# A change to a kernel

A Trainium2 kernel in raw Bass. Each change is traced through the code before it is run; then its result is given, and at the end why.

## The inputs

From the reference program:

~~~python
D_MODEL = 1024
BATCH = 1
SEQ = 256
DEPTH = 2
HEAD_DIM = 64
MOBA_HEADS = 8
MOBA_BLOCK = 256
MOBA_TOPK = 3
SB_HEADS = 8
MLA_HEADS = 8
MLA_Q_LORA = 256
MLA_KV_LORA = 128
MLA_NOPE = 64
MLA_ROPE = 32
MLA_V = 64
MLA_QK = MLA_NOPE + MLA_ROPE
ROPE_THETA = 500000.0
PARTIAL_ROT = HEAD_DIM // 4
Q_BLOCK = 128
D_FF = 2816
N_BRANCH = 3
BRANCH_W = 512
N_SUB = 3
EPS = 1e-6
MOBA_W = MOBA_HEADS * HEAD_DIM
SB_W = SB_HEADS * HEAD_DIM
SPLIT_1 = 3 * MOBA_W
SPLIT_2 = SPLIT_1 + 3 * SB_W
SPLIT_3 = SPLIT_2 + MLA_Q_LORA
SPLIT_4 = SPLIT_3 + MLA_KV_LORA
SPLIT_5 = SPLIT_4 + MLA_ROPE
N_IN = SPLIT_5 + N_BRANCH * D_MODEL
ROPE_THETA_2 = 10000.0
NORM_EPS = 1e-6
BIG = 1e9
NSA_HEADS = 8
NSA_KV_GROUPS = 2
NSA_HEADS_PER_GROUP = NSA_HEADS // NSA_KV_GROUPS
CMP_BLOCK = 32
CMP_STRIDE = 16
CMP_HIDDEN = 256
SLC_BLOCK = 64
SLC_TOPK = 16
WINDOW = 512
NSA_WIDTH = NSA_HEADS * HEAD_DIM
NSA_KV_WIDTH = NSA_KV_GROUPS * HEAD_DIM
DIFF_HEADS = 4
DIFF_QK_WIDTH = DIFF_HEADS * 2 * HEAD_DIM
def setup_inputs(seed=0):
    out = dict(first_inputs(seed))
    for name, value in second_inputs(seed + 1).items():
        if name != "x":
            out[name + "_2"] = value
    return out
def setup_inputs(seed=0):
    import zlib
    import numpy as np
    out = dict(_drawn_inputs(seed))
    spreads = {}
    factors = {'mla_q_norm': 4.281,
     'cmp_pos_k_2': 25.289,
     'cmp_k_w2_2': 2.675,
     'cmp_pos_v_2': 5.178,
     'diff_lq1_2': 4.712,
     'diff_lk1_2': 8.0,
     'diff_lq2_2': 3.483,
     'diff_lk2_2': 8.0,
     'diff_subln_2': 4.208,
     'sgu_norm_2': 8.0,
     'b_merge_2': 8.0,
     'sgu_b_2': 3.443,
     'ffn_norm_2': 2.92}
    for name, (base, spread) in spreads.items():
        noise = np.random.default_rng([zlib.crc32(name.encode()), seed]).standard_normal(out[name].shape)
        drawn = base * np.exp(spread * noise) if base else spread * noise
        out[name] = __import__('jax').numpy.asarray(drawn.astype(out[name].dtype))
    for name, factor in factors.items():
        out[name] = (out[name] * factor).astype(out[name].dtype)
    return out
~~~

## The kernel

This version passes the check below. Parts that the changes do not touch are left out, as marked.

~~~python
import math
from collections import Counter
from contextlib import ExitStack, contextmanager
import numpy as np
import concourse.bass as bass
from concourse import mybir
F32 = mybir.dt.float32
F32R = mybir.dt.float32r
I32 = mybir.dt.int32
ALU = mybir.AluOpType
ACT = mybir.ActivationFunctionType
AX = mybir.AxisListType
P = 128
S = 256
D = 1024
KD = D // P
DEPTH = 2
# ... lines 18 to 21 left out
TW = 2048
RING = 3
# ... lines 24 to 26 left out
MLA_QK = MLA_NOPE + MLA_ROPE
C_CMP, N_CMP = 32, (S - 32) // 16 + 1
# ... lines 29 to 66 left out
LAYER1 = {
    "a_ready": 22, "ada_full0": 36, "ada_full1": 36, "ada_used": 72, "arg_ready": 8, "e_ready": 16, "fills":
    37, "g_chunks": 22, "gates": 12, "gt_ready": 2, "gu_free": 22, "gb_ready": 22, "ga_ready": 22, "ub_ready": 22, "ua_ready": 22, "h_ready": 27, "hh_ready": 27, "hi_ready":
    105, "kr_ready": 1, "l_ready": 8, "lo_ready": 105, "m_free": 6, "merges": 6, "mh_ready": 2, "ml_ready": 2,
# ... lines 71 to 77 stand in the diff
    "ct_ready": 1, "cx_ready": 1, "e_ready": 24, "fills": 32, "g_chunks": 11, "gates": 12, "gh_pre": 1,
    "gh_ready": 1, "gl_ready": 1, "gu_free": 11, "gb_ready": 11, "ga_ready": 11, "ub_ready": 11, "ua_ready": 11, "h_ready": 16, "hh_ready": 16, "hi_ready": 75, "hx_ready": 2,
    "lam_exp": 1, "lam_pre": 1, "lo_ready": 75, "m_free": 6, "merges": 6, "mh_ready": 2, "mix_done": 1,
# ... lines 81 to 87 stand in the diff
            "raw_full2": 2, "sil_ready": 2, "tile_used": 6}
ADA_BESIDE_1 = {"ada_used": 6, "ada_full0": 3, "ada_full1": 3}
# ... lines 90 to 99 left out
    def counts(self, name):
        self.n[name] += 1
        return self.sems[name], UNIT.get(name, 1)
    def next(self, name, k=1):
        self.n[name] += k
        return self.sems[name], self.value(name, self.n[name])
# ... lines 106 to 110 left out
        before = Counter(self.n)
# ... lines 112 to 120 left out
def build(nc, w, ada, xin, cin, posin, const_in, block1_in, par1_in, block2_in, norms2_in, out):
    ctx = ExitStack()
    with ctx:
# ... lines 124 to 126 left out
        whi = sb("whi", [RING, TW], F32R)
        wlo = sb("wlo", [RING, TW], F32R)
        x = sb("x", [KD, S])
        hx = sb("hx", [2, KD, S], F32R)
        hhi, hlo = hx[:, 0, :, :], hx[:, 1, :, :]
# ... lines 132 to 144 left out
        rstd = sb("rstd", [2, S])
# ... lines 146 to 168 left out
        ps = ctx.enter_context(nc.psum_tensor("ps", [P, 8, 512], F32))
        def c(name, rows=P):
            a, b = CONSTS[name]
            return const[0:rows, a:b]
# ... lines 173 to 181 left out
        sq = set_a[:, 0:8, :]
        tmp = set_a[:, 8:16, :]
        ident = c("ident")
        acc = ps[:, 0:4, :].rearrange("p b (c s) -> p (b c) s", c=2)
# ... lines 186 to 192 stand in the diff
                 "yhi_ready", "y_ready",
                 "z_ready", "zm_ready", "l_ready", "sp_ready", "r_ready", "arg_ready", "w_ready",
# ... lines 195 to 275 left out
        def _(sp):
# ... lines 277 to 291 left out
            sp.dma_start(out, tmp).then_inc(s_out, 16)
            sp.wait_ge(s_out, 16)
        @block.tensor
        def _(pe):
            T = Tally(pe, sems)
            mm = nc.tensor.matmul
            free6 = [None]
            fresh_h = [False]
            def blocks(out_ap, pairs, start=True, stop=True, skip=False):
                last = None
                for i, (sh, sl, mh, ml) in enumerate(pairs):
                    first, end = i == 0, i == len(pairs) - 1
                    mm(out_ap, sh, mh, start=start and first, stop=False, skip_group_check=skip)
                    mm(out_ap, sh, ml, start=False, stop=False, skip_group_check=skip)
                    last = mm(out_ap, sl, mh, start=False, stop=stop and end, skip_group_check=skip)
                return last
# ... lines 308 to 311 left out
            def wait_bank6():
                if free6[0]:
                    pe.wait_ge(*T.nth(*free6[0]))
            def open_fill():
                k = T.n["fills"]
                T.n["fills"] += 1
                if k >= 2:
# ... lines 319 to 333 stand in the diff
                                    hhi[:, k, :], hlo[:, k, :]) for k in range(nk)])
                return last
            def tokens(bank, slot):
                for t in range(2):
                    last = blocks(ps[:, bank, t * S:(t + 1) * S],
                                  [(hhi[:, k, t * P:(t + 1) * P], hlo[:, k, t * P:(t + 1) * P],
                                    whi[:, slot, k * S:(k + 1) * S], wlo[:, slot, k * S:(k + 1) * S])
                                   for k in range(KD)])
                return last
            def project(kind):
                slot = tile()
                bank = open_fill()
# ... lines 346 to 356 stand in the diff
            def rotate(perm, src, out_ap):
# ... lines 358 to 361 left out
                mm(out_ap, perm, src, start=True, stop=True).then_inc(*T.counts("rot_ready"))
# ... lines 363 to 367 left out
            def scores(ins, u):
                k = T.n["s_ready"]
                if u >= 2:
                    pe.wait_ge(*T.nth("sm_ready", k - 1))
# ... lines 372 to 375 left out
            def turn(ins, u):
# ... lines 377 to 385 left out
                last.then_inc(*T.counts("t_ready"))
            def weigh(ins, u, before=None):
                per = ins.pair_units
                if u % per == 0:
                    k = T.n["pairs"]
                    T.n["pairs"] += 1
                    if k >= 1:
                        pe.wait_ge(*T.nth("y_ready", k))
# ... lines 394 to 421 left out
            def sticks(beside):
                for s in range(HEADS + 3):
# ... lines 424 to 443 left out
                    if s >= 3:
                        u = s - 3
                        if u % 2 == 0:
                            k = T.n["pairs"]
                            T.n["pairs"] += 1
                            if k >= 1:
                                pe.wait_ge(*T.nth("y_ready", k))
                        pe.wait_ge(*T.next("w_ready"))
# ... lines 452 to 459 left out
            def merge_branch(n):
# ... lines 461 to 470 left out
                last.then_inc(*T.counts("tile_used"))
                free6[0] = ("m_free", T.n["merges"])
            def wait_pairs():
                pe.wait_ge(*T.nth("y_ready", T.n["pairs"]))
            def output_projection():
                for i in range(4):
                    slot = tile()
                    for j in range(2):
                        for half in range(2):
                            if i == j == 0:
                                pe.wait_ge(*T.next("ml_ready"))
                            last = blocks(acc[:, 2 * i + j, :],
                                          [(whi[:, slot, k * 256 + j * P:k * 256 + (j + 1) * P],
                                            wlo[:, slot, k * 256 + j * P:k * 256 + (j + 1) * P],
# ... lines 485 to 501 stand in the diff
                T.n["g_chunks"] += 1
                for bank, summed in ((4, "ga_ready"), (6, "ua_ready")):
# ... lines 504 to 506 left out
                    features_wide(bank, slot).then_inc(*T.counts("tile_used"))
            def down(parity, first=False, end=False):
                slot = tile()
                pe.wait_ge(*T.next("a_ready"))
                for m in range(KD):
                    last = blocks(acc[:, m, :],
                                  [(whi[:, slot, cc * D + m * P:cc * D + (m + 1) * P],
# ... lines 514 to 520 stand in the diff
                down(0, first=True)
                with T.loop((NJ - 3) // 2, FFN_BODY):
                    for parity in (1, 0):
                        gate_up()
                        down(parity)
                gate_up()
                down(1)
                down(0, end=True)
            pe.wait_ge(s_const, 16)
            pe.wait_ge(s_blk1, 32)
            mean()
# ... lines 532 to 538 stand in the diff
                for i in range(4):
                    project("features")
# ... lines 541 to 549 left out
                def beside_moba(s):
# ... lines 551 to 556 left out
                    elif s == 7:
                        slot = tile()
                        features(open_fill(), slot, width=128, chunks=1).then_inc(*T.counts("tile_used"))
# ... lines 560 to 563 left out
                def beside_sticks(s):
                    if s == 0:
                        slot = tile()
                        bank = open_fill()
                        blocks(ps[0:96, bank, 0:S], [(whi[:, slot, k * 96:(k + 1) * 96],
                                                      wlo[:, slot, k * 96:(k + 1) * 96],
                                                      hhi[:, k, :], hlo[:, k, :]) for k in range(KD)])\
                            .then_inc(*T.counts("tile_used"))
                        wait_bank6()
                        pe.wait_ge(*T.next("sq_ready", 2))
                        mm(stat[:, 0, :], c1("inv256"), sq[:, 0, :], start=True, stop=False)
                        mm(stat[:, 0, :], c1("inv256"), sq[:, 1, :], start=False, stop=True)
                        mm(stat[:, 1, :], c1("inv128"), sq[:, 2, :], start=True, stop=True)\
                            .then_inc(*T.counts("stat_ready"))
                        free6[0] = None
                    elif s == 1:
                        slot = tile()
                        wait_h(3)
                        for i in range(4):
                            bank = open_fill()
                            for j in range(2):
                                col = (2 * i + j) * MLA_QK
# ... lines 586 to 590 left out
                            last.then_inc(*T.counts("tile_used" if i == 3 else "part_ready"))
                        pe.wait_ge(*T.nth("pj_out", T.n["fills"] - 4))
                        rotate(c1("perm_mla")[64:96, 64:128], kr, ps[64:128, 6, 0:S])
                    elif s == 2:
                        slot = tile()
                        for i in range(4):
                            bank = open_fill()
                            for j in range(2):
                                col = (2 * i + j) * P
# ... lines 600 to 603 left out
                        for t in range(2):
# ... lines 605 to 610 left out
                            last.then_inc(*T.counts("tile_used" if t == 1 else "part_ready"))
# ... lines 612 to 635 left out
                for half in range(2):
                    merge_gate()
                    merge_gate()
                    if half == 0:
# ... lines 640 to 652 stand in the diff
                pe.wait_ge(s_blk2, layer * 16 + 16)
                free6[0] = None
# ... lines 655 to 661 left out
                for i in range(2):
                    slot = tile()
                    features(open_fill(), slot, chunks=1).then_inc(*T.counts("part_ready"))
                    tokens(open_fill(), slot).then_inc(*T.counts("tile_used"))
# ... lines 666 to 668 left out
                features(open_fill(), slot, width=128, chunks=1).then_inc(*T.counts("tile_used"))
# ... lines 670 to 677 left out
                for kind in range(2):
                    pe.wait_ge(*T.next("xb_ready"))
                    bank = open_fill()
                    for i in range(2):
# ... lines 682 to 687 left out
                        last.then_inc(*T.counts("tile_used"))
# ... lines 689 to 709 left out
                for h in range(HEADS):
                    a = HD * (h % 2)
                    for t in range(2):
                        col = (h - h % 2 + t) * N_CMP
# ... lines 714 to 761 left out
                for i in range(2):
                    pe.wait_ge(*T.next("sq_ready"))
                    if i:
                        pe.wait_ge(*T.nth("rstd_ready", T.n["stat_ready"]))
                    for j in range(2):
                        last = mm(stat[:, j, :], c2("inv128"), sq_od[:, 2 * i + j, :], start=True, stop=True)
                    last.then_inc(*T.counts("stat_ready"))
# ... lines 769 to 778 left out
                for n in (1, 2):
                    for half in range(2):
                        merge_gate()
                        merge_gate()
                        if n == 2 and half == 0:
# ... lines 784 to 795 stand in the diff
            A = nc.scalar.activation
            def split_high():
# ... lines 798 to 800 left out
                if k - (RING - 1) >= 1:
                    act.wait_ge(*T.nth("tile_used", k - (RING - 1)))
                A(whi[:, slot, :], raw[:, slot, :], ACT.Copy).then_inc(*T.counts("hi_ready"))
            def split_ahead():
                if T.n["hi_ready"] < T.n["tile_used"] + RING:
                    split_high()
            def tile_done(wait=True):
                split_ahead()
                if wait:
                    act.wait_ge(*T.next("tile_used"))
                else:
                    T.n["tile_used"] += 1
            def last_tile_done(more, wait):
                if more is None:
                    split_ahead()
                else:
                    with act.If(more):
                        split_ahead()
                tile_done(wait)
# ... lines 820 to 825 left out
            def squares(src, n, ready, dst=None):
                for j in range(n // 2):
                    if ready:
                        act.wait_ge(*T.next(ready))
                    A((sq if dst is None else dst)[:, 2 * j:2 * j + 2, :], src[:, 2 * j:2 * j + 2, :], ACT.Square)\
                        .then_inc(*T.counts("sq_ready"))
# ... lines 832 to 925 left out
            def merged_part(half):
                act.wait_ge(*T.nth("m_free", T.n["gates"] // 2 - 1 + half))
                A(hhi[:, 4 * half:4 * half + 4, :], merged[:, 4 * half:4 * half + 4, :], ACT.Copy, scale=0.5)\
                    .then_inc(*T.counts("mh_ready"))
            def last_merge():
                for half in range(2):
                    for k in range(3):
                        if half == 1 and k == 2:
# ... lines 934 to 943 stand in the diff
                        act.wait_ge(*T.nth("gu_free", T.n["sil_ready"]))
                    A(gate_sum, ps[:, 4:6, S:2 * S], ACT.Copy).then_inc(*T.counts("gb_ready"))
                    split_ahead()
                    act.wait_ge(*T.next("ga_ready"))
                    A(gate_sum, gate_sum, ACT.Silu).then_inc(*T.counts("sil_ready"))
                    act.wait_ge(*T.next("tile_used"))
                    A(up_sum, ps[:, 6:8, S:2 * S], ACT.Copy).then_inc(*T.counts("ub_ready"))
                gate_up()
                gate_up()
                tile_done(False)
                with T.loop((NJ - 3) // 2, FFN_BODY):
                    for _ in range(2):
                        gate_up()
                        tile_done(False)
# ... lines 958 to 964 stand in the diff
                act.dma_start(first_ada[i], ada[i]).then_inc(s_first[i // 4], 16)
# ... lines 966 to 971 left out
            squares(x, KD, "x_ready")
            root()
            split_high()
# ... lines 975 to 982 stand in the diff
                high_parts(1)
# ... lines 984 to 1002 left out
                def beside_sticks(s):
                    if s == 0:
                        A(sq[:, 0:2, :], cq_raw[:, 0:2, :], ACT.Square).then_inc(*T.counts("sq_ready"))
                        A(sq[:, 2, :], cq_raw[:, 2, :], ACT.Square).then_inc(*T.counts("sq_ready"))
# ... lines 1007 to 1009 left out
                        for i in range(3):
                            act.wait_ge(*T.next("t2_ready"))
                            A(smallhi[:, i * S:(i + 1) * S], set_a[:, 4 + i, :], ACT.Copy)\
                                .then_inc(*T.counts("hh_ready"))
# ... lines 1014 to 1034 left out
                        merge_step(s % 3, 1, s // 3)
                use_exp_tanh()
# ... lines 1037 to 1050 stand in the diff
            with T.loop(DEPTH, LAYER2) as layer:
                high_parts()
                act.wait_ge(s_blk2, layer * 16 + 16)
# ... lines 1054 to 1124 left out
                act.wait_ge(*T.next("y_ready", 8))
# ... lines 1126 to 1144 left out
                for half in range(2):
                    for k in range(3):
                        merge_step(k, 1, half)
                    if half == 0:
                        act.wait_ge(*T.next("gh_pre"))
# ... lines 1150 to 1161 stand in the diff
            T = Tally(v, sems)
            tt, ts, stt = nc.vector.tensor_tensor, nc.vector.tensor_scalar, nc.vector.scalar_tensor_tensor
            def over(ap, n, axis=1):
                shape = list(ap.shape)
                shape.insert(axis, n)
                return ap.unsqueeze(axis).broadcast_to(shape)
            def apart():
                nc.vector.memset(spare[:, :], 0.0)
                v.drain()
            def split_low():
                slot = T.n["lo_ready"] % RING
                v.wait_ge(*T.next("hi_ready"))
                tt(wlo[:, slot, :], raw[:, slot, :], whi[:, slot, :].bitcast(F32), ALU.subtract)\
                    .then_inc(*T.counts("lo_ready"))
            def tile_done(wait=True):
                if T.n["lo_ready"] < T.n["tile_used"] + RING:
                    split_low()
                if wait:
                    v.wait_ge(*T.next("tile_used"))
                else:
                    T.n["tile_used"] += 1
            def last_tile_done(more, wait):
                if more is None:
                    split_low()
                else:
                    apart()
                    with v.If(more):
                        split_low()
                tile_done(wait)
            def ada_unit(out_ap):
                slot = T.n["ada_used"] % 2
                v.wait_ge(*T.next(f"ada_full{slot}"))
                nc.vector.tensor_tensor_reduce(adat[:, slot, :], adat[:, slot, :], cact[:, :], 1.0, 0.0,
                                               ALU.mult, ALU.add, out_ap).then_inc(*T.counts("ada_used"))
            def shift_scale(s):
                v.drain()
                tt(modf[:, s, 0:16], modc[:, s, 0:16], p1("ada_b", 24 * s, 16), ALU.add)
                v.drain()
                stt(out=modf[:, s, 8:16], in0=modf[:, s, 8:16], scalar=1.0, in1=p1("norm_pre", 8 * s, 8),
                    op0=ALU.add, op1=ALU.mult)
                v.drain()
            def gate_of(s, weight):
                v.drain()
                tt(modf[:, s, 16:24], modc[:, s, 16:24], p1("ada_b", 24 * s + 16, 8), ALU.add)
                v.drain()
                stt(out=modf[:, s, 16:24], in0=modf[:, s, 16:24], scalar=1.0, in1=p1("norm_post", 8 * s, 8),
                    op0=ALU.add, op1=ALU.mult)
                if weight != 1.0:
# ... lines 1210 to 1220 stand in the diff
                root()
                for i in range(KD + 1):
                    if i < KD:
                        stt(out=tmp[:, i, :], in0=x[:, i, :], scalar=gain[:, i:i + 1], in1=rstd[:, 0, :],
                            op0=ALU.mult, op1=ALU.mult).then_inc(*T.counts("t2_ready"))
                    m = i - 1
                    if m < 0:
                        continue
                    v.wait_ge(*T.next("hh_ready"))
                    if shift is None:
                        last = tt(hlo[:, m, :], tmp[:, m, :], hhi[:, m, :].bitcast(F32), ALU.subtract)
                    else:
                        last = stt(out=hlo[:, m, :], in0=tmp[:, m, :], scalar=shift[:, m:m + 1],
# ... lines 1234 to 1255 stand in the diff
                tt(scratch, rot, sin, ALU.mult)
                v.drain()
                tt(dst, dst, scratch, ALU.add).then_inc(*T.counts("rope_done"))
                v.drain()
            rot6 = ps[:, 6, :].rearrange("p (c s) -> p c s", c=2)
            def masks(ins, u, e0):
# ... lines 1262 to 1269 left out
                last.then_inc(*T.counts("sm_ready"))
# ... lines 1271 to 1289 left out
            def pair_low(n, pair):
                v.wait_ge(*T.next("yhi_ready"))
                tt(ylo[:, n % 2, pair, :], ps[:, 3, 0:S],
                   yhi[:, n % 2, pair, :].bitcast(F32), ALU.subtract).then_inc(*T.counts("y_ready"))
# ... lines 1294 to 1309 left out
            def sticks(n, beside):
                w0 = T.n["w_ready"]
                for s in range(HEADS + 3):
# ... lines 1313 to 1324 left out
                    if 1 <= s <= HEADS:
                        u = s - 1
                        v.wait_ge(*T.next("l_ready"))
                        stt(out=bufB[:, u % 2, :], in0=bufA[:, u % 2, :], scalar=0.0, in1=bufB[:, u % 2, :],
                            op0=ALU.max, op1=ALU.add).then_inc(*T.counts("sp_ready"))
# ... lines 1330 to 1334 left out
            def merge_step(k, n, half, later=False):
# ... lines 1336 to 1348 left out
                else:
                    stt(out=gs[:, :, :], in0=gs[:, :, :], scalar=1.0, in1=branch, op0=ALU.add, op1=ALU.mult)
                    v.drain()
                    tt(m, m, gs[:, :, :], ALU.add).then_inc(*T.counts("m_free"))
# ... lines 1353 to 1361 left out
            def last_merge(beside=lambda half: None):
                for half in range(2):
# ... lines 1364 to 1367 left out
                    if half == 0:
# ... lines 1369 to 1380 stand in the diff
                    if ada_units == 3:
                        ada_unit(adac[:, i:i + 1])
                def ada(step, turn=None, count=ada_units):
                    def units():
                        for i in range(2 if ada_units == 3 else 0, count):
# ... lines 1386 to 1400 left out
                def gate_up():
# ... lines 1402 to 1404 left out
                    tt(gate_sum, gate_sum, ps[:, 4:6, 0:S], ALU.add).then_inc(*T.counts("ga_ready"))
# ... lines 1406 to 1408 left out
                    tt(up_sum, up_sum, ps[:, 6:8, 0:S], ALU.add).then_inc(*T.counts("ua_ready"))
                    v.drain()
                    v.wait_ge(*T.next("sil_ready"))
                    tt(a32, gate_sum, up_sum, ALU.mult).then_inc(*T.counts("gu_free"))
# ... lines 1413 to 1425 left out
                extra = {3: ADA_BESIDE_1, 2: ADA_BESIDE_2, 0: {}}[ada_units]
# ... lines 1427 to 1431 left out
                gate_up()
# ... lines 1433 to 1439 stand in the diff
            nc.vector.tensor_copy(posf, pos_in[:, :])
            v.drain()
            ts(ang, posf, c("invf"), None, ALU.mult)
            v.drain()
            for i, quarter in enumerate((0.25, 0.0)):
                ts(kf, ang, 1.0 / (2 * math.pi), quarter, ALU.mult, ALU.add)
# ... lines 1446 to 1463 left out
            for i in range(16):
                if i % 4 == 0:
                    v.wait_ge(s_first[i // 4], 64)
                if i == 4:
                    v.wait_ge(s_x, 16)
                    for j in range(4):
# ... lines 1470 to 1477 stand in the diff
            v.wait_ge(s_load, 16 * N_LOADS)
            cos1, sin1 = tables[:, 0, :], tables[:, 1, :]
            cosm, sinm = tables[64:96, 2, :], tables[64:96, 3, :]
            with T.loop(DEPTH, LAYER1) as layer:
                nc.vector.tensor_copy(par1[:, :], par1_all[:, bass.ds(layer * N_PAR1, N_PAR1)])
                shift_scale(0)
                ts(gate_b[:, 0:24], p1("b_gate"), 0.5, None, ALU.mult)
# ... lines 1485 to 1506 left out
                def beside_sticks(s):
                    if s == 0:
# ... lines 1509 to 1512 left out
                        for i in range(3):
                            g = p1("q_norm", i, 1) if i < 2 else p1("kv_norm")
                            stt(out=set_a[:, 4 + i, :], in0=cq_raw[:, i, :], scalar=g, in1=rstd[:, i // 2, :],
                                op0=ALU.mult, op1=ALU.mult).then_inc(*T.counts("t2_ready"))
                        v.drain()
                        for i in range(3):
                            v.wait_ge(*T.next("hh_ready"))
                            tt(smalllo[:, i * S:(i + 1) * S], set_a[:, 4 + i, :],
                               smallhi[:, i * S:(i + 1) * S].bitcast(F32), ALU.subtract)\
                                .then_inc(*T.counts("h_ready"))
# ... lines 1523 to 1541 left out
                def beside_mla(s):
                    if s < 6:
                        merge_step(s % 3, 1, s // 3)
# ... lines 1545 to 1551 stand in the diff
                add_normed(modf[:, 2, 16:24])
            v.nop().then_inc(*T.counts("block1_over"))
            v.wait_ge(*T.next("tab_ready"))
            cos2, sin2 = tables2[:, 0, :], tables2[:, 1, :]
            with T.loop(DEPTH, LAYER2) as layer:
                nc.vector.tensor_copy(norms2[:, :], norms2_all[:, bass.ds(layer * 16, 16)])
                nc.vector.tensor_copy(lam[:, 6:8], c("lam_init")[:, bass.ds(layer * 2, 2)])
                v.drain()
                normed(norms2[:, 0:8])
                v.wait_ge(s_blk2, layer * 16 + 16)
# ... lines 1562 to 1647 left out
                tt(rsum[:, 0, :], esum[:, :, 0], esum[:, :, 1], ALU.add).then_inc(*T.counts("vsum_ready"))
# ... lines 1649 to 1671 left out
                tt(set_b[:, 0:4, :], set_b[:, 0:4, :], u_act, ALU.mult).then_inc(*T.counts("gh_pre"))
                v.drain()
                for half in range(2):
                    for k in range(3):
                        merge_step(k, 1, half)
                    if half == 0:
                        v.wait_ge(*T.next("gh_ready"))
                        tt(ylo[:, 0, :, :], set_b[:, 0:4, :], yhi[:, 0, :, :].bitcast(F32), ALU.subtract)\
# ... lines 1680 to 1690 stand in the diff
                           op0=ALU.mult, op1=ALU.mult)
            last.then_inc(s_final, 1)
        @block.gpsimd
        def _(g):
            g.dma_start(par1_all[:, :], par1_in).then_inc(s_load, 16)
            g.dma_start(norms2_all[:, :], norms2_in[:, 0:16 * DEPTH]).then_inc(s_load, 16)
            g.dma_start(final_norm[:, :], norms2_in[:, 16 * DEPTH:16 * DEPTH + KD]).then_inc(s_load, 16)
# ... lines 1698 to 1737 left out
    half = HD // 2
# ... lines 1739 to 1783 left out
def weight_tiles(inp):
# ... lines 1785 to 1789 left out
    def ffn(wg, wu, wd):
        def down(j):
            put(slab(wd[256 * j:256 * j + 256], 0, D))
        for j in range(NJ):
            put(slab(wg, 256 * j))
            put(slab(wu, 256 * j))
            if j >= 1:
                down(j - 1)
        down(NJ - 1)
    def merge(gates, g0, branch, n_):
        for half in range(2):
# ... lines 1801 to 1881 left out
~~~

## The check

Each version is built for the chip and then run in the instruction-level simulator with its race detector on. The run must end, and the outputs must be finite and agree with the reference within bounds. A version can fail by a data race, a semaphore race, a deadlock, NaN or inf, wrong values, a read of memory that it has not written, or a refusal by the build. The simulator fills memory that was never written with NaN and refuses most reads of bytes that still belong to an earlier tile. The race detector takes semaphore waits and drains, with what follows from them, as order. Queue order serves between TensorE's matmuls and transposes, except in the row-tile case below; on another engine it does not order a compute instruction's write after an earlier compute instruction's read, whatever the distance. It also counts as data races, when nothing orders them, two engines on one PSUM bank and 32-partition quadrant, reads included; two matmuls from different row tiles of one tiling mode into one bank and quadrant; and two Pool instructions in which different Q7 cores both read or both write the same 16 partitions, the cores being counted from each operand's start partition. A wait on an engine's compute instruction covers its earlier compute instructions. Most reads of SBUF or PSUM bytes last written under another tensor's name are refused, padding included.

## Change 1, to the kernel above

~~~diff
--- before.py
+++ after.py
@@ -71,7 +71,7 @@
     "o_ready": 24, "p_ready": 16, "pairs": 12, "part_ready": 8, "pj_out": 37, "pt_ready": 16, "r_ready": 8,
     "raw_full0": 35, "raw_full1": 35, "raw_full2": 35, "rope_done": 9, "rot_ready": 9, "rstd_ready": 7,
     "s_ready": 16, "sil_ready": 22, "sm_ready": 16, "sp_ready": 8, "sq_ready": 26, "stat_ready": 7,
-    "sum_ready": 12, "t2_ready": 27, "t_ready": 16, "tile_used": 105, "w_ready": 8, "x_ready": 12, "y_ready":
+    "sum_ready": 9, "bank_done": 6, "t2_ready": 27, "t_ready": 16, "tile_used": 105, "w_ready": 8, "x_ready": 12, "y_ready":
     12, "yhi_ready": 12, "z_ready": 8, "zm_ready": 8}
 LAYER2 = {
     "a_ready": 11, "aux_out": 5, "aux_ready": 5, "cl_ready": 1, "cp_ready": 1, "cs_ready": 1, "ct_out": 1,
@@ -81,7 +81,7 @@
     "ml_ready": 2, "o_ready": 20, "odt_ready": 4, "oh_ready": 4, "ol_ready": 1, "p_ready": 20, "pairs": 8,
     "part_ready": 2, "pj_out": 32, "pt_ready": 20, "raw_full0": 25, "raw_full1": 25, "raw_full2": 25,
     "rope_done": 8, "rot_ready": 8, "rstd_ready": 4, "s_ready": 24, "sg_ready": 1, "sil_ready": 11,
-    "sm_ready": 24, "sq_ready": 10, "stat_ready": 4, "sum_ready": 4, "t2_ready": 16, "t_ready": 20,
+    "sm_ready": 24, "sq_ready": 10, "stat_ready": 4, "sum_ready": 6, "bank_done": 3, "t2_ready": 16, "t_ready": 20,
     "tile_used": 75, "ug_ready": 1, "vq_ready": 1, "vr_ready": 1, "vs_ready": 1, "vsum_ready": 1, "wt_ready":
     1, "x_ready": 8, "xb32_ready": 2, "xb_ready": 2, "y_ready": 8, "yhi_ready": 4}
 FFN_BODY = {"a_ready": 2, "g_chunks": 2, "gu_free": 2, "gb_ready": 2, "ga_ready": 2, "ub_ready": 2, "ua_ready": 2, "hi_ready": 6, "lo_ready": 6, "raw_full0": 2, "raw_full1": 2,
@@ -186,7 +186,7 @@
         stat = ps[:, 6, :].rearrange("p (c s) -> p c s", c=2)
         names = ["raw_full0", "raw_full1", "raw_full2", "hi_ready", "lo_ready", "tile_used",
                  "ada_full0", "ada_full1", "ada_used", "c_ready", "block1_over", "gt_ready", "first_used",
-                 "x_ready", "sq_ready", "sum_ready", "stat_ready", "t2_ready", "hh_ready", "h_ready",
+                 "x_ready", "sq_ready", "sum_ready", "bank_done", "stat_ready", "t2_ready", "hh_ready", "h_ready",
                  "sil_ready", "gu_free", "a_ready", "gb_ready", "ga_ready", "ub_ready", "ua_ready",
                  "pj_out", "rot_ready", "rope_done",
                  "s_ready", "sm_ready", "e_ready", "p_ready", "t_ready", "pt_ready", "o_ready",
@@ -319,15 +319,18 @@
                     pe.wait_ge(*T.nth("pj_out", k - 1))
                 return 4 + k % 2
             def features(bank, slot, width=256, nk=KD, chunks=2):
+                if fresh_h[0]:
+                    for k in range(KD):
+                        pe.wait_ge(*T.next("h_ready"))
+                        for i in range(chunks):
+                            col = k * width + i * P
+                            last = blocks(ps[:, bank, i * S:(i + 1) * S],
+                                          [(whi[:, slot, col:col + P], wlo[:, slot, col:col + P],
+                                            hhi[:, k, :], hlo[:, k, :])],
+                                          start=(k == 0 and i == 0), stop=(k == KD - 1), skip=True)
+                    fresh_h[0] = False
+                    return last
                 for i in range(chunks):
-                    if fresh_h[0] and i == 0:
-                        for k in range(KD):
-                            pe.wait_ge(*T.next("h_ready"))
-                            blocks(ps[:, bank, 0:S],
-                                   [(whi[:, slot, k * width:k * width + P], wlo[:, slot, k * width:k * width + P],
-                                     hhi[:, k, :], hlo[:, k, :])], start=(k == 0), stop=(k == KD - 1))
-                        fresh_h[0] = False
-                        continue
                     last = blocks(ps[:, bank, i * S:(i + 1) * S],
                                   [(whi[:, slot, k * width + i * P:k * width + (i + 1) * P],
                                     wlo[:, slot, k * width + i * P:k * width + (i + 1) * P],
@@ -346,11 +349,19 @@
                 last = features(bank, slot) if kind == "features" else tokens(bank, slot)
                 last.then_inc(*T.counts("tile_used"))
             def mean():
-                T.n["sq_ready"] += 4
-                for i in range(4):
-                    if i % 2 == 0:
-                        pe.wait_ge(*T.next("sum_ready"))
-                    last = mm(stat[:, 0, :], c("inv1024"), sq[:, i // 2 * 4 + i % 2, :], start=(i == 0), stop=(i == 3))
+                for b in range(4):
+                    pe.wait_ge(*T.next("sq_ready"))
+                    for m in (2 * b, 2 * b + 1):
+                        last = mm(stat[:, 0, :], c("inv1024"), sq[:, m, :], start=(m == 0), stop=(m == KD - 1))
+                last.then_inc(*T.counts("stat_ready"))
+            def bank_mean(b):
+                if b < 3:
+                    pe.wait_ge(*T.next("sum_ready"))
+                    mm(stat[:, 0, :], c("inv1024"), sq[:, 2 * b, :], start=(b == 0), stop=False)
+                    return
+                pe.wait_ge(*T.next("sq_ready", 4))
+                for m in (6, 7):
+                    last = mm(stat[:, 0, :], c("inv1024"), sq[:, m, :], start=False, stop=(m == 7))
                 last.then_inc(*T.counts("stat_ready"))
             def wait_h(n):
                 pe.wait_ge(*T.next("h_ready", n))
@@ -485,17 +496,23 @@
                                             hhi[:, k, :], hlo[:, k, :]) for k in range(4 * half, 4 * half + 4)],
                                           start=(half == 0), stop=(half == 1))
                     last.then_inc(*T.counts("tile_used"))
+                    if i == 2:
+                        wait_bank6()
+                        bank_mean(0)
+                for b in (1, 2, 3):
+                    bank_mean(b)
             def features_wide(bank, slot):
-                for i in range(2):
-                    for k in range(KD):
-                        if fresh_h[0] and i == 0:
-                            pe.wait_ge(*T.next("h_ready"))
-                        col = k * 256 + i * P
-                        mm(ps[:, bank + i, :].rearrange("p (a s) -> p a s", a=2), whi[:, slot, col:col + P],
-                           hx[:, :, k, :], start=(k == 0), stop=False)
-                        last = mm(ps[:, bank + i, 0:S], wlo[:, slot, col:col + P], hhi[:, k, :],
-                                  start=False, stop=(k == KD - 1))
-                    fresh_h[0] = False
+                order = [(i, k) for k in range(KD) for i in range(2)] if fresh_h[0] else \
+                    [(i, k) for i in range(2) for k in range(KD)]
+                for i, k in order:
+                    if fresh_h[0] and i == 0:
+                        pe.wait_ge(*T.next("h_ready"))
+                    col = k * 256 + i * P
+                    mm(ps[:, bank + i, :].rearrange("p (a s) -> p a s", a=2), whi[:, slot, col:col + P],
+                       hx[:, :, k, :], start=(k == 0), stop=False)
+                    last = mm(ps[:, bank + i, 0:S], wlo[:, slot, col:col + P], hhi[:, k, :],
+                              start=False, stop=(k == KD - 1))
+                fresh_h[0] = False
                 return last
             def gate_up():
                 n = T.n["g_chunks"]
@@ -514,7 +531,14 @@
                                     wlo[:, slot, cc * D + m * P:cc * D + (m + 1) * P],
                                     yhi[:, parity, cc, :], ylo[:, parity, cc, :]) for cc in range(2)],
                                   start=first and m % 2 == 0, stop=end, skip=True)
+                    if end and m in (1, 3, 5):
+                        last.then_inc(*T.counts("bank_done"))
+                    if end and m == 5:
+                        bank_mean(0)
                 last.then_inc(*T.counts("tile_used"))
+                if end:
+                    for b in (1, 2, 3):
+                        bank_mean(b)
             def ffn():
                 gate_up()
                 gate_up()
@@ -532,7 +556,6 @@
             with T.loop(DEPTH, LAYER1):
                 fresh_h[0] = True
                 ffn()
-                mean()
                 mean()
                 fresh_h[0] = True
                 free6[0] = None
@@ -640,13 +663,10 @@
                         wait_pairs()
                     merge_branch(2)
                 output_projection()
-                wait_bank6()
                 free6[0] = None
-                mean()
                 mean()
                 fresh_h[0] = True
                 ffn()
-                mean()
                 mean()
             with T.loop(DEPTH, LAYER2) as layer:
                 fresh_h[0] = True
@@ -784,12 +804,9 @@
                             pe.wait_ge(*T.next("gl_ready"))
                         merge_branch(n)
                 output_projection()
-                wait_bank6()
                 free6[0] = None
-                mean()
                 fresh_h[0] = True
                 ffn()
-                mean()
         @block.scalar
         def _(act):
             T = Tally(act, sems)
@@ -934,10 +951,16 @@
                             merged_part(0)
                         merge_step(k, 2, half)
                 merged_part(1)
-            def output_projection():
+            def bank_squares(b, plain):
+                if plain:
+                    act.wait_ge(*T.next("x_ready"))
+                A(sq[:, 2 * b:2 * b + 2, :], (x if plain else acc)[:, 2 * b:2 * b + 2, :], ACT.Square)\
+                    .then_inc(*T.counts("sq_ready"))
+            def output_projection(plain):
                 for i in range(4):
-                    tile_done(wait=(i == 3))
-            def ffn(more=None):
+                    tile_done(wait=not plain)
+                    bank_squares(i, plain)
+            def ffn(plain, more=None):
                 def gate_up():
                     tile_done()
                     if T.n["sil_ready"] >= 1:
@@ -958,7 +981,17 @@
                 gate_up()
                 use_ln_exp()
                 last_tile_done(more, False)
-                last_tile_done(more, True)
+                if more is None:
+                    split_ahead()
+                else:
+                    with act.If(more):
+                        split_ahead()
+                for b in range(4):
+                    if plain:
+                        T.n["bank_done" if b < 3 else "tile_used"] += 1
+                    else:
+                        act.wait_ge(*T.next("bank_done" if b < 3 else "tile_used"))
+                    bank_squares(b, plain)
             act.dma_start(pos_in, posin.partition_broadcast(P)).then_inc(s_pos, 16)
             act.dma_start(const[:, :], const_in).then_inc(s_const, 16)
             for i in (*range(4, 8), *range(12, 16)):
@@ -975,8 +1008,7 @@
             split_high()
             with T.loop(DEPTH, LAYER1):
                 high_parts(0)
-                ffn()
-                squares(acc, KD, None)
+                ffn(False)
                 root()
                 squares(x, KD, "x_ready")
                 root()
@@ -1037,14 +1069,12 @@
                 attend(mla, 2, beside_mla)
                 last_merge()
                 use_ln_exp()
-                output_projection()
-                squares(acc, KD, None)
+                output_projection(False)
                 root()
                 squares(x, KD, "x_ready")
                 root()
                 high_parts(2)
-                ffn()
-                squares(acc, KD, None)
+                ffn(False)
                 root()
                 squares(x, KD, "x_ready")
                 root()
@@ -1150,12 +1180,10 @@
                         A(yhi[:, 0, :, :], set_b[:, 0:4, :], ACT.Copy).then_inc(*T.counts("gh_ready"))
                 last_merge()
                 use_ln_exp()
-                output_projection()
-                squares(x, KD, "x_ready")
+                output_projection(True)
                 root()
                 high_parts()
-                ffn(layer < DEPTH - 1)
-                squares(x, KD, "x_ready")
+                ffn(True, layer < DEPTH - 1)
                 root()
         @block.vector
         def _(v):
@@ -1210,11 +1238,9 @@
                     v.drain()
                     ts(modf[:, s, 16:24], modf[:, s, 16:24], weight, None, ALU.mult)
                 v.drain()
-            def square_sums():
-                for i in (0, 4):
-                    v.wait_ge(*T.next("sq_ready", 2))
-                    tt(sq[:, i:i + 2, :], sq[:, i:i + 2, :], sq[:, i + 2:i + 4, :], ALU.add)\
-                        .then_inc(*T.counts("sum_ready"))
+            def bank_sum(b):
+                v.wait_ge(*T.next("sq_ready"))
+                tt(sq[:, 2 * b, :], sq[:, 2 * b, :], sq[:, 2 * b + 1, :], ALU.add).then_inc(*T.counts("sum_ready"))
             def root():
                 v.wait_ge(*T.next("rstd_ready"))
             def normed(gain, shift=None):
@@ -1234,22 +1260,27 @@
                                    in1=hhi[:, m, :].bitcast(F32), op0=ALU.add, op1=ALU.subtract)
                     last.then_inc(*T.counts("h_ready"))
             def add_normed(gate_):
-                square_sums()
+                for b in range(3):
+                    bank_sum(b)
+                T.n["sq_ready"] += 1
                 root()
-                for m in (0, 4):
-                    tt(tmp[:, m:m + 4, :], acc[:, m:m + 4, :], over(rstd[:, 0, :], 4), ALU.mult)
-                v.drain()
-                for m in range(KD):
-                    last = stt(out=x[:, m, :], in0=tmp[:, m, :], scalar=gate_[:, m:m + 1], in1=x[:, m, :],
-                               op0=ALU.mult, op1=ALU.add)
-                    if m % 2:
-                        last.then_inc(*T.counts("x_ready"))
-                square_sums()
-            def add_plain():
-                for j in range(4):
-                    tt(x[:, 2 * j:2 * j + 2, :], x[:, 2 * j:2 * j + 2, :], acc[:, 2 * j:2 * j + 2, :], ALU.add)\
-                        .then_inc(*T.counts("x_ready"))
-                square_sums()
+                for half in range(2):
+                    for b in (2 * half, 2 * half + 1):
+                        tt(tmp[:, 2 * b:2 * b + 2, :], acc[:, 2 * b:2 * b + 2, :], over(rstd[:, 0, :], 2), ALU.mult)
+                    v.drain()
+                    for m in range(4 * half, 4 * half + 4):
+                        last = stt(out=x[:, m, :], in0=tmp[:, m, :], scalar=gate_[:, m:m + 1], in1=x[:, m, :],
+                                   op0=ALU.mult, op1=ALU.add)
+                        if m % 2:
+                            last.then_inc(*T.counts("x_ready"))
+                T.n["sq_ready"] += 4
+            def add_plain(b):
+                tt(x[:, 2 * b:2 * b + 2, :], x[:, 2 * b:2 * b + 2, :], acc[:, 2 * b:2 * b + 2, :], ALU.add)\
+                    .then_inc(*T.counts("x_ready"))
+                if b:
+                    bank_sum(b - 1)
+                if b == 3:
+                    T.n["sq_ready"] += 1
             def rope(dst, src, rot, cos, sin, scratch):
                 v.wait_ge(*T.next("rot_ready"))
                 tt(dst, src, cos, ALU.mult)
@@ -1369,12 +1400,14 @@
                         beside(0)
                 merged_part(1)
                 beside(1)
-            def output_projection(after=lambda: None):
+            def output_projection(plain, after=lambda: None):
                 for i in range(4):
                     if i == 3:
                         after()
-                    tile_done(wait=(i == 3))
-            def ffn(ada_units=0, ada_if=None, after=lambda: None, more=None):
+                    tile_done(wait=plain)
+                    if plain:
+                        add_plain(i)
+            def ffn(ada_units=0, ada_if=None, after=lambda: None, more=None, plain=False):
                 chunk = [0]
                 modulations = modc[:, :, :].rearrange("p a b -> p (a b)")
                 def unit(i):
@@ -1433,7 +1466,22 @@
                 last_tile_done(more, False)
                 ada(10, count=2)
                 after()
-                last_tile_done(more, True)
+                if more is None:
+                    split_low()
+                else:
+                    apart()
+                    with v.If(more):
+                        split_low()
+                if not plain:
+                    T.n["bank_done"] += 3
+                    T.n["tile_used"] += 1
+                    return
+                for b in range(4):
+                    if b < 3:
+                        v.wait_ge(*T.next("bank_done"))
+                    else:
+                        v.wait_ge(*T.next("tile_used"))
+                    add_plain(b)
             v.wait_ge(s_const, 16)
             v.wait_ge(s_pos, 16)
             posf, ang, kf = bufA[:, 0, 0:S], bufA[:, 1, 0:S], bufB[:, 0, 0:S]
@@ -1470,8 +1518,7 @@
                         v.nop().then_inc(*T.counts("x_ready"))
                 nc.vector.tensor_tensor_reduce(first_ada[i], first_ada[i], cact[:, :], 1.0, 0.0, ALU.mult, ALU.add,
                                                modc[:, 0, i:i + 1]).then_inc(*T.counts("first_used"))
-                if i == 7:
-                    square_sums()
+            T.n["sq_ready"] += 4
             split_low()
             split_low()
             v.wait_ge(s_blk1, 32)
@@ -1545,7 +1592,7 @@
                         last_modulation(16 + s)
                 attend(mla, 2, beside_mla)
                 last_merge(lambda half: last_modulation(22 + half))
-                output_projection(lambda: (gate_of(1, 1.0), shift_scale(2)))
+                output_projection(False, lambda: (gate_of(1, 1.0), shift_scale(2)))
                 add_normed(modf[:, 1, 16:24])
                 normed(modf[:, 2, 8:16], modf[:, 2, 0:8])
                 ffn(ada_units=2, ada_if=layer < DEPTH - 1, after=lambda: gate_of(2, 0.5))
@@ -1680,11 +1727,9 @@
                             .then_inc(*T.counts("gl_ready"))
                 last_merge()
                 v.nop().then_inc(*T.counts("mix_done"))
-                output_projection()
-                add_plain()
+                output_projection(True)
                 normed(norms2[:, 8:16])
-                ffn(more=layer < DEPTH - 1)
-                add_plain()
+                ffn(more=layer < DEPTH - 1, plain=True)
             root()
             for m in range(KD):
                 last = stt(out=tmp[:, m, :], in0=x[:, m, :], scalar=final_norm[:, m:m + 1], in1=rstd[:, 0, :],
~~~

### Trace

1. Hunks in order.
- LAYER1/LAYER2: `sum_ready` 12→9 and 4→6; new `bank_done` 6 and 3, also added to `names`.
- `features`: with fresh h, k becomes the outer loop over both chunks of one bank, with `skip=True`.
- `mean` waits per bank of squares; new `bank_mean(b)` writes `stat` (bank 6).
- PE `output_projection`: `bank_mean` inside. `features_wide`: k-outer when fresh. `down(end)`: `bank_done`, `bank_mean`. Several `mean()` calls go.
- ACT: `bank_squares`, new `output_projection(plain)`, new tail of `ffn`; separate `squares(acc…)` calls go.
- DVE: `bank_sum` replaces `square_sums`; `add_normed` by halves; `add_plain(b)` per bank; `ffn(plain)`; the prelude sum goes.

2. Counts. LAYER1 calls `add_normed` three times, each with three `bank_sum`: 9. LAYER2 runs `add_plain` over four banks twice; `if b: bank_sum(b - 1)` gives 3 each: 6. `bank_done` fires at m = 1, 3, 5, so two FFNs give 6 and one gives 3. `sq_ready` in LAYER1: six sets of 4 plus 2 for `cq_raw` is 26, as declared. In LAYER2 the projection and the FFN give 4 + 4, with 2 left for unchanged code (the `sq_od` waits). On DVE, `add_normed` advances its count by 3 + 1 + 4 = 8, what two `square_sums` calls advanced. On PE, `bank_mean(3)` takes 4 at once and `mean` takes 4 singly. The tallies agree.

3. `features`, fresh, chunks=2. Do two groups in one bank destroy each other? At k=0, i=0 the first matmul has start True and clears the bank's bits; columns 0:256 are set. At k=0, i=1 start is False over columns 256:512, whose bits are clear, so it overwrites, and its next two matmuls add. No later start touches the bank. This is the first idiom the Trainium skill's PSUM page gives for groups sharing a bank: one `first_mm`, disjoint columns. Weight indices `k * width + i * P` equal those of the plain path. With chunks=1 only columns 0:256 are used. `h_ready` is waited once per k, eight in all.

4. `features_wide`, fresh: order (0,0),(1,0),(0,1)… Chunk i writes bank+i, so each start=(k==0) clears only its own bank. The wait at i==0 precedes i==1 of the same k. Eight waits, same arithmetic.

5. `bank_mean` arithmetic. `bank_sum` leaves sq[2b]+sq[2b+1] in sq[2b] for b=0..2; PE multiplies sq[0], sq[2], sq[4], then sq[6] and sq[7]. All eight chunks are counted once; start is only at b=0 and stop at m=7. `sq_ready` by 4 covers bank 3's squares. Every operand is a full 128-partition SBUF tile with output in one bank.

6. Does the projection deadlock when not plain? Let U tiles be used. ACT at i: split tile U+2+i, which needs `tile_used` ≥ U+i; then wait U+1+i; then square bank i. DVE runs four `split_low` calls unwaited, the last needing ACT's split of U+5, hence `tile_used` U+3. PE increments that at the end of i=2, before `bank_mean(0)`. So DVE passes, reaches `bank_sum(0)`, whose `sq_ready` ACT gave at i=0, and PE is released to i=3. ACT's squares have no direct wait on DVE there. No cycle.

7. The plain case. DVE i=0: split, wait U+1, `add_plain(0)` gives `x_ready`; ACT squares bank 0 and goes on to split U+3. DVE i=1 needs that split, waits U+2, adds, then `bank_sum(0)` needs square 0, which is available. PE after i=2 needs `sum_ready` of b=0, already issued at i=1. DVE i=3 needs split U+5, which ACT makes after squaring bank 2, whose `x_ready` came at i=2. It then waits U+4, which PE reaches. The chain always moves forward.

8. FFN tail. ACT splits, then, when not plain, waits `bank_done` for b=0, 1, 2 and `tile_used` for b=3. PE at m=5 stops for `sum_ready`. Not plain: DVE's last `split_low` needs ACT's split, made before any square; `after()` uses DVE alone in the printed lines; then `bank_sum(0)` needs `bank_done` 1, given at m=1. Plain: `add_plain(1)` waits the second `bank_done`, given at m=3, and then sums bank 0. PE continues to m=6, 7. The old second check inside `tile_done` was a no-op after the split (count already used+RING), so its removal changes no ring count. `apart()` still precedes `v.If`.

9. PSUM conflicts. Does ACT or DVE read an acc bank that PE still writes? acc chunk m is in bank m//2; `bank_done` follows m=2b+1, and `down` never returns to that bank. In the projection, tile i fills chunks 2i and 2i+1, bank i. In `add_plain` DVE alone reads acc while ACT reads x. In `add_normed` DVE reads acc after `root()`, which is behind ACT's squares through `stat_ready`.

10. Bank 6. In the FFN the up result lies there; DVE's read `ps[:, 6:8, 0:S]` precedes the product. ACT's `ub_ready` read precedes ACT's later squares, whose chain yields `sum_ready`, which PE awaits. In the projection `wait_bank6()` now stands before `bank_mean(0)` and takes the last `m_free`. The following `mean()` writes `stat` only after x squares that ACT issues behind `root()`, so ACT's read of `stat` is covered.

11. Early writes of `sq`, which is `set_a[:, 0:8]`. Earlier DVE users precede `ml_ready`, awaited for both halves in tile 0 before its `tile_used`, or in the FFN precede the last `a_ready`. Prior PE reads ended before `stat_ready`. x squares overwrite sq after `root()` on ACT, and that `stat_ready` is behind all three `sum_ready`. The lines of `last_modulation` are left out.

12. DVE's own order. `add_normed`: tmp half, `drain`, read; the second half uses other chunks, and its own drain follows. In `normed`, x written by the last `add_plain` or `stt` is read after `rstd_ready`, reached through `x_ready`, `sq_ready`, `stat_ready`. That closes the read after write without a drain.

13. Removed waits. `block1_over` rides on a `nop`, and DVE no longer waits for x's squares before it. The Trainium skill's PSUM page warns that a nop's increment is no completion signal. Its consumers are left out; the instructions just before it touch tmp, x, `rstd` and `modf`, of which x and `rstd` stay live, so no printed line overwrites them on that signal. The prelude's sum is replaced by `T.n["sq_ready"] += 4`, and DVE's next use of the result is through `root()`. `sum_ready` now starts at 0 for both its users.

14. Weighing. No printed line yields a race, cycle or wrong sum. The residual risk is hidden aliases of `set_a` and the users of `block1_over`. The riskiest new access is PE's write of bank 6 during the tail of the projection and of `down`, closed by `wait_bank6()` and by the `sum_ready` wait. A pass is forecast.

Verdict before the run: it passes the check (chance of passing: 77 in 100).

### Result

The version passed the check. It also gave the right result on a Trainium2 chip.

## Why change 1 passed

A near version deadlocked:

~~~text
DeadlockException: Deadlock detected!
simulate(): machine quiescent with 34 timeline(s) still parked — deadlock:
  core 0 I-12561: parked on SemWait { wait: SyncWait { sync_type: semaphore, id: 104, ant_name: Some("lo_ready"), wait_mode: sem_ge_reg, wait_value: None, wait_reg: Some("SP_tmp_78") }, receive_overhead_ns: 0 }
  core 0 I-12687: parked on SemWait { wait: SyncWait { sync_type: semaphore, id: 105, ant_name: Some("tile_used"), wait_mode: sem_ge_reg, wait_value: None, wait_reg: Some("DVE_tmp_10200") }, receive_overhead_ns: 11 }
[cut]
~~~

From that version to this one (the hunks that bear on the fault; 3 others are left out):

~~~diff
--- before.py
+++ after.py
@@ -952,12 +952,14 @@
                         merge_step(k, 2, half)
                 merged_part(1)
-            def result_squares(i):
-                A(sq[:, 2 * i:2 * i + 2, :], acc[:, 2 * i:2 * i + 2, :], ACT.Square).then_inc(*T.counts("sq_ready"))
-            def output_projection(squared):
+            def bank_squares(b, plain):
+                if plain:
+                    act.wait_ge(*T.next("x_ready"))
+                A(sq[:, 2 * b:2 * b + 2, :], (x if plain else acc)[:, 2 * b:2 * b + 2, :], ACT.Square)\
+                    .then_inc(*T.counts("sq_ready"))
+            def output_projection(plain):
                 for i in range(4):
-                    tile_done(wait=squared or i == 3)
-                    if squared:
-                        result_squares(i)
-            def ffn(squared, more=None):
+                    tile_done(wait=not plain)
+                    bank_squares(i, plain)
+            def ffn(plain, more=None):
                 def gate_up():
                     tile_done()
@@ -986,10 +988,9 @@
                         split_ahead()
                 for b in range(4):
-                    if b < 3:
-                        act.wait_ge(*T.next("bank_done"))
+                    if plain:
+                        T.n["bank_done" if b < 3 else "tile_used"] += 1
                     else:
-                        act.wait_ge(*T.next("tile_used"))
-                    if squared:
-                        result_squares(b)
+                        act.wait_ge(*T.next("bank_done" if b < 3 else "tile_used"))
+                    bank_squares(b, plain)
             act.dma_start(pos_in, posin.partition_broadcast(P)).then_inc(s_pos, 16)
             act.dma_start(const[:, :], const_in).then_inc(s_const, 16)
@@ -1180,10 +1181,8 @@
                 last_merge()
                 use_ln_exp()
-                output_projection(False)
-                squares(x, KD, "x_ready")
+                output_projection(True)
                 root()
                 high_parts()
-                ffn(False, layer < DEPTH - 1)
-                squares(x, KD, "x_ready")
+                ffn(True, layer < DEPTH - 1)
                 root()
         @block.vector
@@ -1406,5 +1405,5 @@
                     if i == 3:
                         after()
-                    tile_done(wait=plain or i == 3)
+                    tile_done(wait=plain)
                     if plain:
                         add_plain(i)
@@ -1474,4 +1473,8 @@
                     with v.If(more):
                         split_low()
+                if not plain:
+                    T.n["bank_done"] += 3
+                    T.n["tile_used"] += 1
+                    return
                 for b in range(4):
                     if b < 3:
~~~

The place most easily broken is PE's halt inside its own tail. At `if end and m == 5:` it enters `bank_mean(0)`, which waits `sum_ready` before the last chunks and before `last.then_inc(*T.counts("tile_used"))`. DVE must therefore reach `bank_sum(0)` without the last `tile_used`. For non-plain work `if not plain:` with `T.n["tile_used"] += 1` and `return` ensures this; in the projection `tile_done(wait=plain)` does.

The near version lacked that return, so DVE waited `tile_used` first while PE waited `sum_ready`: a cycle on every schedule. The first is likely the tail of LAYER1's opening `ffn`. The message shows I-12687, with a DVE register, parked on `tile_used`. I-12561, with an SP register, is parked on `lo_ready`, likely downstream. PE's wait is cut from the message.

Two more cycles stood in the near version, not run that far. DVE's `wait=plain or i == 3` blocked before `add_normed` in the projection. In plain work ACT squared x only after the last `tile_used`, while `bank_sum(0)` needed the first square; `bank_squares(b, plain)`, waiting only `x_ready`, removes that. The rule comes from the code: no engine may wait for an increment that follows a wait for a contribution which it makes only after its own wait.

The trace in hindsight. The forecast was right. Steps 6 to 8 decided it: they follow the three-engine chain and find `tile_used` U+3 given "at the end of i=2, before `bank_mean(0)`", with DVE needing no later count when not plain, and `bank_done` 1 enough for ACT's first square. Recounted: `sum_ready` 9 and 6, `bank_done` 6 and 3, `sq_ready` 26 and 10 all hold.

Step 14 ranked the bank 6 write as riskiest, whereas the near run shows the wait cycle was the tighter place. The pass settles, for the simulator, the doubts over `block1_over` and aliases of `set_a`; steps 11 and 13 rested on left-out lines there. The chip run gave the right result too.

To carry over. When a reduction moves into the tail of the producer that feeds it, list the waits each helper engine makes before its first contribution, and check that none needs an increment the producer gives only after waiting for that contribution; do it for each mode of a shared routine.
